# A change to a kernel

A Trainium2 kernel in raw Bass. Each change is traced through the code before it is run; then its result is given, and at the end why.

## The inputs

From the reference program:

~~~python
D_MODEL = 2048
BATCH = 1
SEQ = 256
DEPTH = 1
HEAD_DIM = 128
N_HEADS_DSA = 8
N_HEADS_MOBA = 8
KV_LATENT = 256
IDX_HEADS = 16
IDX_DIM = 64
DSA_TOPK_MAX = 256
MOBA_BLOCK = 256
MOBA_TOPK_MAX = 3
N_MEM = 256
N_HEADS_MEM = 4
D_FF = -(-8 * D_MODEL // (3 * 256)) * 256
ATTN_Q_BLOCK = 128
MOBA_Q_BLOCK = 64
DSA_WIDTH = N_HEADS_DSA * HEAD_DIM
MOBA_WIDTH = N_HEADS_MOBA * HEAD_DIM
MEM_WIDTH = N_HEADS_MEM * HEAD_DIM
SPLIT_SIZES = (DSA_WIDTH, KV_LATENT, IDX_HEADS * IDX_DIM, IDX_DIM, IDX_HEADS,
               MOBA_WIDTH, MOBA_WIDTH, MOBA_WIDTH, D_MODEL, D_MODEL)
IN_WIDTH = sum(SPLIT_SIZES)
ALPHA = (2.0 * DEPTH) ** 0.25
BETA = (8.0 * DEPTH) ** -0.25
LN_EPS = 1e-5
CHUNK = 64
Q_BLOCK = 128
N_HEADS = 4
BRANCH_W = N_HEADS * HEAD_DIM
N_BRANCH = 3
LEFT_CHUNKS = 8
BAND = (LEFT_CHUNKS + 1) * CHUNK
MAX_REL = 128
N_REL = 2 * MAX_REL + 1
QKVG_COLS = N_BRANCH * 4 * BRANCH_W
IN_COLS = QKVG_COLS + N_HEADS + N_BRANCH * D_MODEL
EPS = 1e-6
NEG = -1e30
def setup_inputs(seed=0):
    out = dict(first_inputs(seed))
    for name, value in second_inputs(seed + 1).items():
        if name != "x":
            out[name + "_2"] = value
    return out
def setup_inputs(seed=0):
    import zlib
    import numpy as np
    out = dict(_drawn_inputs(seed))
    spreads = {}
    factors = {'b_gate': 8.0,
     'kv_norm_g': 8.0,
     'idx_k_norm_g': 8.0,
     'idx_k_norm_b': 8.0,
     'norm_g_2': 7.067,
     'b_f_2': 64.0,
     'b_gate_2': 8.0,
     'qk_norm_g_2': 8.0}
    for name, (base, spread) in spreads.items():
        noise = np.random.default_rng([zlib.crc32(name.encode()), seed]).standard_normal(out[name].shape)
        drawn = base * np.exp(spread * noise) if base else spread * noise
        out[name] = __import__('jax').numpy.asarray(drawn.astype(out[name].dtype))
    for name, factor in factors.items():
        out[name] = (out[name] * factor).astype(out[name].dtype)
    return out
~~~

## The kernel

This version passes the check below. Parts that the changes do not touch are left out, as marked.

~~~python
from contextlib import ExitStack, contextmanager
import concourse.bass as bass
from concourse import mybir
F32 = mybir.dt.float32
F32R = mybir.dt.float32r
ACT = mybir.ActivationFunctionType
ALU = mybir.AluOpType
AX = mybir.AxisListType
ds = bass.ds
P = 128
S = 256
R = S // P
# ... lines 13 to 15 left out
NB = 512
# ... lines 17 to 20 left out
LAT, IDX_H, IDX_D = 256, 16, 64
# ... lines 22 to 44 left out
KIDX_W = IDX_D + IDX_H
FIRST_W = LAT + KIDX_W
# ... lines 47 to 60 left out
        self.engine, self.per, self.local, self.loop_at = engine, per, {}, None
        self.base = {name: 1 for names in TOKENS.values() for name in names}
    def value(self, name, back=0):
        fixed = self.base.get(name, 0) + self.local.get(name, 0) - back
        if self.loop_at is None:
            return fixed
        i, key = self.loop_at
        step = self.per.get((key, name), 0)
        assert fixed > 0 or step == 0 or self.per.get("counting"), (key, name, fixed)
        return fixed + i * step if step else fixed
    def next(self, name, n=1):
        self.local[name] = self.local.get(name, 0) + n
        return self.value(name)
    def mark(self, mark, name):
        self.per[("mark", mark)] = self.value(name)
    def at(self, mark):
        return self.per.get(("mark", mark), 1)
    @contextmanager
    def loop(self, eng, name, n):
        for k, v in self.local.items():
            self.base[k] = self.base.get(k, 0) + v
        self.local = {}
        key = (self.engine, name)
        with eng.Fori(0, n) as i:
            self.loop_at = (i, key)
            yield i
        self.loop_at = None
        for k, v in self.local.items():
            if self.per.get("counting"):
                self.per[(key, k)] = v
            assert self.per[(key, k)] == v
            self.base[k] = self.base.get(k, 0) + n * v
        self.local = {}
def some(value):
    return not isinstance(value, int) or value > 0
def two_blocks(nc, a, out, per):
    ctx = ExitStack()
    with ctx:
        def sb(name, shape, dt=F32):
            return ctx.enter_context(nc.sbuf_tensor("b_" + name, shape, dt))
        sems = {}
        def sem(name):
            if name not in sems:
                sems[name] = ctx.enter_context(nc.semaphore("s_" + name))
            return sems[name]
        stage = sb("stage", [P, SLOTS, GK, NB])
        w_hi = sb("w_hi", [P, SLOTS, GK, NB], F32R)
        w_lo = sb("w_lo", [P, SLOTS, GK, NB], F32R)
        x_hi = sb("x_hi", [P, KT, S], F32R)
        x_lo = sb("x_lo", [P, KT, S], F32R)
        vec_a = sb("vec_a", [P, D])
        vec_b = sb("vec_b", [P, D])
        ident = sb("ident", [P, P])
        ones = sb("ones", [P, P])
        causal = sb("causal", [P, CW])
        strict_t = sb("strict_t", [P, CW])
        lower = sb("lower", [P, P])
        nat = sb("nat", [P, R, NB])
        logits = sb("logits", [P, 2, NB])
        probs_t = sb("probs_t", [P, NB])
        aux_a = sb("aux_a", [P, NB])
        aux_b = sb("aux_b", [P, NB])
        q_st = sb("q_st", [P, S])
        v_st = sb("v_st", [P, R, HD])
        best8 = sb("best8", [P, 8])
        qk_g = sb("qk_g", [P, 4])
        bf_v = sb("bf_v", [P, H_B2])
        logf = sb("logf", [P, R, H_B2])
        f_a = sb("f_a", [P, R, H_B2])
        f_b = sb("f_b", [P, R, H_B2])
        c_q = sb("c_q", [P, R, H_B2])
        stats = sb("stats", [P, R, 4, 6])
        mv = sb("mv", [P, R, 2])
        sd = sb("sd", [P, R * 4])
        rstd = sb("rstd", [P, R * 4])
        ssq = sb("ssq", [P, R * 4])
        rms = sb("rms", [P, R])
        nmax = sb("nmax", [P, R])
        mem_max = sb("mem_max", [P, H_MEM, R])
        mem_sum = sb("mem_sum", [P, H_MEM, R])
# ... lines 141 to 146 stand in the diff
        (qi_st, relu_s, score, lat_nat, lat_t, kidx2, kidx_t, w_uk_st, bias_d, bias_m, w_idx, kv_g,
         ik_g, ik_b) = shared(
            ("qi_st", [P, 2, S], F32),
            ("relu_s", [P, CW], F32),
            ("score", [P, CW], F32),
            ("lat_nat", [P, R, LAT], F32),
            ("lat_t", [P, 2, S], F32),
            ("kidx2", [P, R, 2 * IDX_D], F32),
            ("kidx_t", [P, S], F32),
            ("w_uk_st", [P, LAT], F32),
            ("bias_d", [P, CW], F32),
            ("bias_m", [P, CW], F32),
            ("w_idx", [P, R, IDX_H], F32),
            ("kv_g", [P, LAT], F32),
            ("ik_g", [P, IDX_D], F32),
            ("ik_b", [P, IDX_D], F32),
        )
        bias4 = sb("bias4", [P, H_B2, CW], F32)
        silu_g = sb("silu_g", [P, R, NB], F32)
        upto = sb("upto", [P, R, S], F32)
        wf = sb("wf", [P, KT, H_B2], F32)
        wf2 = sb("wf2", [P, KT, 2 * H_B2], F32R)
        f_t = sb("f_t", [2 * H_B2, S], F32)
        g_col = sb("g_col", [P, KT], F32)
        sb("pad_small", [P, 1024])
        (qkm_t, vm, qi_t, qd_t, oh, ol, gate_a) = shared(
            ("qkm_t", [P, 2 * H_MOBA, S], F32), ("vm", [P, R, H_MOBA * HD], F32),
            ("qi_t", [P, IDX_H // 2, S], F32), ("qd_t", [P, H_DSA, S], F32),
            ("oh", [P, H_DSA, S], F32R), ("ol", [P, H_DSA, S], F32R), ("gate_a", [P, R, D], F32))
        (_, _, v_dsa) = shared(
            ("pad1", [P, 2 * H_MOBA, S], F32), ("pad2", [P, R, H_MOBA * HD], F32),
            ("v_dsa", [P, R, H_DSA * HD], F32))
        (_, gate_b) = shared(("pad", [P, 3 * 8 * S], F32), ("gate_b", [P, R, D], F32))
        x_res = sb("x_res", [P, R, D])
        (mem_nat, mem_hi, mem_lo, kmem_t, vmem) = shared(
            ("mem_nat", [P, R, D], F32), ("mem_hi", [P, KT, S], F32R), ("mem_lo", [P, KT, S], F32R),
            ("kmem_t", [P, H_MEM, S], F32), ("vmem", [P, R, H_MEM * HD], F32))
        (qmem_t, om_h, om_l) = shared(
            ("qmem_t", [P, H_MEM, S], F32), ("om_h", [P, H_MEM, S], F32R), ("om_l", [P, H_MEM, S], F32R))
        (ff_h, ff_l) = shared(("ff_h", [P, 4 * 4, S], F32R), ("ff_l", [P, 4 * 4, S], F32R))
        (q2_t, k2_t, v2, s2_t, y_h, y_l, gate2, merged2) = shared(
            ("q2_t", [P, H_B2, S], F32), ("k2_t", [P, H_B2, S], F32), ("v2", [P, R, BR_W], F32),
            ("s2_t", [P, H_B2, S], F32), ("y_h", [P, H_B2, S], F32R), ("y_l", [P, H_B2, S], F32R),
            ("gate2", [P, R, D], F32), ("merged2", [P, R, D], F32))
        lat_hi, lat_lo = oh[:, 0:2, :], ol[:, 0:2, :]
        x_in = gate_a
        ps = ctx.enter_context(nc.psum_tensor("b_ps", [P, 8, NB], F32))
        ACC, TP, SC, AUX, PT, OT = 0, 2, 4, 5, 6, 7
        MEM_SC, MEM_PT = (ACC, ACC + 1, SC, AUX), (PT, TP, TP + 1, PT)
        mem_exp = (logits[:, 0, :], logits[:, 1, :], nat[:, 0, :], nat[:, 1, :])
        mem_pt = (probs_t, aux_a, probs_t, aux_a)
        mem_out = [ps[:, bank, 0:S] for bank in (OT, ACC, OT, ACC)]
        ext = nc.dram_tensor("rel_ext", [H_B2, 2 * S - 1], F32).ap()
        block = ctx.enter_context(nc.Block())
        def flat(x):
            return x.rearrange("p a n -> p (a n)")
        def width(g):
            return NB if not isinstance(g, int) or g >= KT // GK else FIRST_W
        @block.sync
        def _(sp):
            c = Counts("sp", per)
            def group(w, row, col, n=NB):
                slot = c.local.get("g", 0) + (c.base.get("g", 0))
                slot %= SLOTS
                back = c.value("g", SLOTS - 1)
                if some(back):
                    sp.wait_ge(sem("lo_done"), back)
                for at, width_, to in ((col, n, 0),) if n == NB else ((C_LAT, LAT, 0), (C_KIDX, KIDX_W, LAT)):
                    src = w[row:row + GK * P, ds(at, width_)].rearrange("(t p) n -> p t n", p=P)
                    sp.dma_start(stage[:, slot, :, to:to + width_], src).then_inc(sem(f"landed{slot}"), 16)
                c.next("g")
            def blockw(w, row, col, kts=KT, n=NB):
                for j in range(kts // GK):
                    group(w, row + j * GK * P, col, n)
# ... lines 221 to 232 stand in the diff
            group(a["w_in"], 3 * GK * P, C_LAT, FIRST_W)
            x_chunk(2)
            x_chunk(3)
            for j in range(4, KT // GK):
                group(a["w_in"], j * GK * P, C_LAT, FIRST_W)
            blocks("q_idx", a["w_in"], 0, C_QIDX, 2)
            blocks("q_dsa", a["w_in"], 0, C_QDSA, 2)
            blocks("qk_m", a["w_in"], 0, C_QM, 4)
            for b in range(2):
                blockw(a["w_in"], 0, C_VM + b * NB)
            for b in range(H_DSA * HD // NB):
                slot = c.value("g") % SLOTS
                sp.wait_ge(sem("lo_done"), c.value("g", SLOTS - 1))
                src = a["w_uv"][b * 4 * LAT:(b + 1) * 4 * LAT, :].rearrange("(h t p) d -> t p h d", p=P, t=GK)
                for t in range(GK):
                    sp.dma_start(stage[:, slot, t, :].rearrange("p (h d) -> p h d", h=4), src[t])\
                      .then_inc(sem(f"landed{slot}"), 16)
                c.next("g")
            for gcol, wo in ((C_GA, a["w_o_dsa"]), (C_GB, a["w_o_moba"])):
                blocks(f"gate{gcol}", a["w_in"], 0, gcol, 4)
                blocks(f"up{gcol}", wo, 0, 0, 4, 8)
            blocks("w_out", a["w_out"], 0, 0, 4)
            for b in range(2):
                blockw(a["w_kv_mem"], 0, b * NB)
            blockw(a["w_q_mem"], 0, 0)
            for b in range(4):
                blockw(a["w_o_mem"], 0, b * NB, 4)
            for f0, nf in FFN_PARTS:
                with c.loop(sp, f"ffn_in{f0}", nf) as i:
                    blockw(a["w_ffn_in"], 0, (i + f0) * NB)
                    blockw(a["w_ffn_in"], 0, (i + f0) * NB + D_FF)
                if nf == 4:
                    blocks(f"ffn_out{f0}", a["w_ffn_out"], f0 * NB, 0, 4, 4 * nf)
                else:
                    with c.loop(sp, f"ffn_out{f0}", 2) as i:
                        for b in range(2):
                            blockw(a["w_ffn_out"], f0 * NB, (i * 2 + b) * NB, 4 * nf)
            for n in range(3):
                for b in range(4):
                    blockw(a["w_in_2"], 0, (4 * n + (0, 1, 3, 2)[b]) * BR_W)
                blocks(f"gate2_{n}", a["w_in_2"], 0, C_G2 + n * D, 4)
                with c.loop(sp, f"up2_{n}", 2) as i:
                    for b in range(2):
                        blockw(a["w_up_2"], n * BR_W, (i * 2 + b) * NB, 4)
            for b in range(4):
                blockw(a["w_out_2"], 0, b * NB)
            assert c.value("g") == N_GROUPS, (c.value("g"), N_GROUPS)
            for b in range(4):
                sp.wait_ge(sem("tile_out1"), c.at(f"final{b}"))
                sp.dma_start(out[:, b * NB:(b + 1) * NB].rearrange("(r p) n -> p r n", p=P),
                             x_res[:, :, b * NB:(b + 1) * NB]).then_inc(sem("out"), 16)
            sp.wait_ge(sem("out"), 16 * 4)
        @block.gpsimd
        def _(pool):
            c = Counts("pool", per)
            def load(dst, src, name, **how):
                pool.dma_start(dst, src, **how).then_inc(sem(name), 16)
            def rows(v):
                return v.partition_broadcast(P)
            pool.memset(ident[:, :], 0.0).then_inc(sem("pool_step"), 1)
            pool.wait_ge(sem("pool_step"), c.next("pool_step"))
            pool.affine_select(out=ident[:, :], in_=ident[:, :], compare_op=ALU.not_equal, fill=1.0,
                               base=0, pattern=[[-1, P]], channel_multiplier=1).then_inc(sem("ident"), 1)
            load(kv_g[:, :], rows(a["kv_norm_g"]), "small")
            load(ik_g[:, :], rows(a["idx_k_norm_g"]), "small")
            load(ik_b[:, :], rows(a["idx_k_norm_b"]), "small")
            pool.memset(ones[:, :], 1.0).then_inc(sem("pool_step"), 1)
            pool.wait_ge(sem("pool_step"), c.next("pool_step"))
            pool.memset(causal[:, :], 0.0).then_inc(sem("pool_step"), 1)
            pool.wait_ge(sem("pool_step"), c.next("pool_step"))
            pool.memset(strict_t[:, :], 0.0).then_inc(sem("pool_step"), 1)
            pool.wait_ge(sem("pool_step"), c.next("pool_step"))
            pool.memset(lower[:, :], 1.0).then_inc(sem("pool_step"), 1)
            pool.wait_ge(sem("pool_step"), c.next("pool_step"))
            pool.iota(bias_m[:, 0:P], pattern=[[1, P]], base=0, channel_multiplier=-1,
                      allow_small_or_imprecise_dtypes=True).then_inc(sem("pool_step"), 1)
            pool.wait_ge(sem("pool_step"), c.next("pool_step"))
            pool.iota(bias_m[:, P:CW], pattern=[[1, S]], base=-P, channel_multiplier=-1,
                      allow_small_or_imprecise_dtypes=True).then_inc(sem("pool_step"), 1)
            pool.wait_ge(sem("pool_step"), c.next("pool_step"))
# ... lines 313 to 362 left out
            def merge(name, merged, gate, tiles):
                with c.loop(pool, name, D // NB) as i:
                    cols = ds(i * NB, NB)
                    for r in range(R):
                        pool.wait_ge(sem(f"tile_out{r}"), i + tiles + 1)
                        ins = pool.tensor_tensor(merged[:, r, cols], merged[:, r, cols], gate[:, r, cols], ALU.add)
# ... lines 369 to 391 left out
            for m in range(3):
                pool.wait_ge(sem("norm_ready"), m + 1)
                for n in (2, 3):
                    cols = slice(n * NB, (n + 1) * NB)
                    for r in range(R):
                        x = x_res[:, r, cols]
# ... lines 398 to 400 left out
                    for r in range(R):
                        x = x_res[:, r, cols]
                        pool.wait_ge(sem("pool_step"), c.value("pool_step", 1))
                        pool.tensor_tensor(x, x, vec_a[:, cols], ALU.mult).then_inc(sem("pool_step"), 1)
                        c.next("pool_step")
                    for r in range(R):
                        x = x_res[:, r, cols]
                        pool.wait_ge(sem("pool_step"), c.value("pool_step", 1 - r))
                        ins = pool.tensor_tensor(x, x, vec_b[:, cols], ALU.add)
                    ins.then_inc(sem("late_chunk"), 1)
                pool.wait_ge(sem("chunk"), 3 * (m + 1))
                pool.wait_ge(sem("late_chunk"), 2 * (m + 1))
                if m < 2:
                    load(vec_a[:, :], rows(a["ln_g"][m + 1, :]), "vec")
                    load(vec_b[:, :], rows(a["ln_b"][m + 1, :]), "vec")
            load(vec_a[:, :], rows(a["b_gate_2"][0, 0:D]), "vec")
            pool.wait_ge(sem("ext"), 32)
            for n in range(3):
                pool.wait_ge(sem("tp_free"), c.at(f"q2_{n}"))
                pool.wait_ge(sem("tile_out1"), c.at(f"v2_{n}"))
                stage_heads(f"branch{n}", H_B2, q2_t if n < 2 else k2_t, v2)
                if n < 2:
                    pool.wait_ge(sem("tile_out1"), c.at(f"gates2_{n}"))
                    load(vec_a[:, :], rows(a["b_gate_2"][0, (n + 1) * D:(n + 2) * D]), "vec")
                if n == 0:
                    pool.wait_ge(sem("s_read"), c.at("forget"))
                    for h in range(H_B2):
                        for lo, hi in TILE_COLS:
                            src = bass.AP(tensor=ext.tensor, offset=ext.offset + h * (2 * S - 1) + P,
                                          ap=[[1, P], [1, hi - lo]])
                            load(bias4[:, h, lo:hi], src, "rel")
                else:
                    merge(f"merge{n}", merged2, gate2, c.at(f"ups{n}"))
                    c.mark(f"summed_b{n}", "summed")
        @block.tensor
        def _(pe):
            c = Counts("pe", per)
            mm, T = nc.tensor.matmul, nc.tensor.transpose
            def group(kt, first, last, hi, lo, n=NB):
                slot = (c.base.get("g", 0) + c.local.get("g", 0)) % SLOTS
                pe.wait_ge(sem("lo_done"), c.next("lo_done"))
                for r in range(R):
                    if first and some(c.value(f"tile_out{r}")):
                        pe.wait_ge(sem(f"tile_out{r}"), c.value(f"tile_out{r}"))
                    for t in range(GK):
                        rows = slice(r * P, (r + 1) * P)
                        for k, (x, w) in enumerate(((hi, w_hi), (hi, w_lo), (lo, w_hi))):
                            ins = mm(ps[:, ACC + r, 0:n], x[:, kt + t, rows], w[:, slot, t, 0:n],
                                     start=first and t == 0 and k == 0, stop=last and t == GK - 1 and k == 2)
                    if r == 1:
                        ins.then_inc(sem("w_used"), 1)
                    elif last:
                        ins.then_inc(sem("tile0_done"), 1)
                c.next("g")
            def weights(kts=KT, hi=x_hi, lo=x_lo, n=NB, hook=None, before=None):
                groups = kts // GK
                for j in range(groups):
                    if before:
                        before(j)
                    group(j * GK, j == 0, j == groups - 1, hi, lo, n)
                    if hook:
                        hook(j)
                for r in range(R):
                    c.next(f"tile_out{r}")
            def turn(ready):
                pe.wait_ge(sem("tp_free"), c.value("tp_free"))
                for r in range(R):
                    ready(r)
                    for j in range(4):
                        ins = T(ps[:, TP + j // 2, (j % 2) * S + r * P:(j % 2) * S + (r + 1) * P],
                                nat[:, r, j * P:(j + 1) * P], ident[:, :])
                        if r == 1 and j % 2:
                            ins.then_inc(sem("tp_done"), 1)
                c.next("tp_free", 2)
            def left(r):
                pe.wait_ge(sem(f"tile_out{r}"), c.value(f"tile_out{r}"))
            def nat_ready(r):
                if r == 0:
                    pe.wait_ge(sem("nat_ready"), c.next("nat_ready"))
            def feed_batch(src, t):
                for kk in range(2):
                    for r in range(R):
                        ins = T(ps[:, TP + t % 2, kk * S + r * P:kk * S + (r + 1) * P],
                                src[:, r, (2 * t + kk) * P:(2 * t + kk + 1) * P], ident[:, :])
                ins.then_inc(sem("tp_done"), 1)
                c.next("tp_free")
            def feed_weights(src, ready, **how):
                pe.wait_ge(sem("tp_free"), c.value("tp_free"))
                for t in range(2):
# ... lines 490 to 495 stand in the diff
                def after(j):
                    if j + 2 < KT // 2:
                        ready(j + 2)
                        feed_batch(src, j + 2)
                    if last:
                        last(j)
                weights(before=before, hook=after, **how)
            def normed(m):
                def by_chunk(t):
                    if t < 3:
                        pe.wait_ge(sem("chunk"), 3 * m + t + 1)
                    elif t in (4, 6):
                        pe.wait_ge(sem("late_chunk"), 2 * m + t // 2 - 1)
                return by_chunk
            def scores(pairs):
                pe.wait_ge(sem("s_read"), c.value("s_read"))
                for t, (lo, hi) in enumerate(TILE_COLS):
                    for k, (q, keys) in enumerate(pairs):
                        ins = mm(ps[:, SC, lo:hi], q[:, t * P:(t + 1) * P], keys(hi - lo),
                                 start=k == 0, stop=k == len(pairs) - 1)
                ins.then_inc(sem("s_done"), 1)
                c.next("s_read")
            def turn_probs():
                pe.wait_ge(sem("p_ready"), c.next("p_ready"))
                pe.wait_ge(sem("pt_ready"), c.value("pt_ready"))
                for j in range(3):
                    ins = T(ps[:, PT, j * P:(j + 1) * P], logits[:, 0, j * P:(j + 1) * P], ident[:, :])
                ins.then_inc(sem("t_done"), 1)
                c.next("pt_ready")
            def weigh(bank, col, v0, v1):
                mm(ps[:, bank, col:col + S], v0, probs_t[:, 0:S], start=True, stop=False)
                return mm(ps[:, bank, col + P:col + S], v1, probs_t[:, S:CW], start=False, stop=True)
            def outputs():
                pe.wait_ge(sem("pt_ready"), c.value("pt_ready"))
                pe.wait_ge(sem("o_free"), c.value("o_free"))
                pe.wait_ge(sem("v_staged"), c.next("v_staged"))
                weigh(OT, 0, v_st[:, 0, :], v_st[:, 1, :]).then_inc(sem("o_done"), 1)
                c.next("o_free")
# ... lines 534 to 543 stand in the diff
            pe.wait_ge(sem("tp_free"), c.value("tp_free"))
            pe.wait_ge(sem("nat_ready"), c.next("nat_ready", 2))
            for r in range(R):
                T(ps[:, TP, r * P:(r + 1) * P], kidx2[:, r, :], ident[:, :])
            T(ps[:, TP, S:S + P], kidx2[:, 0, :], ident[:, :]).then_inc(sem("tp_done"), 1)
            for r in range(R):
                for ct in range(2):
                    ins = T(ps[:, TP + 1, ct * S + r * P:ct * S + (r + 1) * P],
                            lat_nat[:, r, ct * P:(ct + 1) * P], ident[:, :])
            ins.then_inc(sem("tp_done"), 1)
            c.next("tp_free", 2)
            with c.loop(pe, "q_dsa", 2):
                weights()
                turn(left)
            with c.loop(pe, "qk_m", 4):
                pe.wait_ge(sem("qi_staged"), c.next("qi_staged"))
                def index_head(j):
                    if j % 2:
                        return
                    n = j // 2
                    half = slice((n % 2) * IDX_D, (n % 2 + 1) * IDX_D)
                    pe.wait_ge(sem("idx_read"), c.value("idx_read"))
                    for t, (lo, hi) in enumerate(TILE_COLS):
                        ins = mm(ps[:, AUX, lo:hi], qi_st[half, n // 2, t * P:(t + 1) * P],
                                 kidx_t[half, 0:hi - lo], start=True, stop=True)
                    ins.then_inc(sem("idx_done"), 1)
                    c.next("idx_read")
                weights(hook=index_head)
                turn(left)
            for b in range(2):
                weights()
            pe.wait_ge(sem("idx_read"), c.value("idx_read"))
            pe.wait_ge(sem("lat_lo"), 1)
            for b in range(H_DSA * HD // NB):
                weights(kts=GK, hi=lat_hi, lo=lat_lo)
            with c.loop(pe, "dsa", 4) as i:
                def query_latent(h):
                    pe.wait_ge(sem("uk"), c.next("uk", 16))
                    pe.wait_ge(sem("x_ready"), c.value("x_ready"))
                    for ct in range(2):
                        ins = mm(ps[:, AUX, ct * S:(ct + 1) * S], w_uk_st[:, ct * P:(ct + 1) * P],
                                 qd_t[:, ds(h, 1), :], start=True, stop=True)
                    ins.then_inc(sem("x_done"), 1)
                    c.next("x_ready")
                def lat_scores():
                    pe.wait_ge(sem("x_ready"), c.value("x_ready"))
                    scores([(aux_a[:, ct * S:(ct + 1) * S], lambda n, ct=ct: lat_t[:, ct, 0:n])
                            for ct in range(2)])
                def dsa(j):
                    if j == 0:
                        query_latent(i * 2)
                    elif j == 1:
                        lat_scores()
                    elif j == 2:
                        query_latent(i * 2 + 1)
                    elif j == 3:
                        turn_probs()
                    elif j == 4:
                        outputs()
                        lat_scores()
                    elif j == 6:
                        turn_probs()
                    elif j == 7:
                        outputs()
                weights(hook=dsa)
            pe.wait_ge(sem("o_free"), c.value("o_free"))
            with c.loop(pe, "up_a", 4):
                weights(kts=8, hi=oh, lo=ol)
            km_t = qkm_t[:, H_MOBA:, :]
            with c.loop(pe, "moba", 4) as i:
                def head_scores(h, keys):
                    pe.wait_ge(sem("q_staged"), c.next("q_staged"))
                    scores([(q_st, lambda n: keys[:, ds(h, 1), 0:n])])
                def moba(j):
                    if j in (0, 3):
                        head_scores(i * 2 + (j == 3), km_t)
                    if j in (2, 5):
                        turn_probs()
                    if j in (3, 6):
                        outputs()
# ... lines 624 to 638 left out
            feed_weights(gate_a, merged_by("summed1"))
# ... lines 640 to 642 left out
            feed_weights(mem_nat, lambda t: None, hi=mem_hi, lo=mem_lo)
            turn(left)
            weights(hi=mem_hi, lo=mem_lo)
            feed_weights(x_res, normed(0))
# ... lines 647 to 657 left out
            def mem_turn(h):
                pe.wait_ge(sem("p_ready"), c.next("p_ready"))
                for kt in range(2):
                    for r in range(R):
                        ins = T(ps[:, MEM_PT[h], kt * S + r * P:kt * S + (r + 1) * P],
                                mem_exp[h][:, r * S + kt * P:r * S + (kt + 1) * P], ident[:, :])
# ... lines 664 to 681 left out
            for f0, nf in FFN_PARTS:
                if f0 == 0:
                    feed_weights(x_res, normed(1))
# ... lines 685 to 708 left out
            for n in range(3):
                def turn_at_3(j):
                    if j == 3:
                        turn(nat_ready)
                    if n == 0 and j == 4:
                        pe.wait_ge(sem("f_nat"), 1)
                        for r in range(R):
                            ins = T(ps[:, AUX, S + r * 8:S + (r + 1) * 8], f_t[:, r * P:(r + 1) * P],
                                    ident[0:2 * H_B2, 0:2 * H_B2])
# ... lines 718 to 739 left out
                if n == 0:
                    feed_weights(x_res, normed(2), hook=forget_logits)
# ... lines 742 to 779 left out
            feed_weights(merged2, merged_by("summed_b2"))
# ... lines 781 to 783 left out
        def _(act):
# ... lines 785 to 797 left out
                   .then_inc(sem("hi"), 1)
                c.next("hi")
            def weights(kts=KT, hook=None):
                groups = kts // GK
                for j in range(groups):
                    for _ in range(1 if groups == 1 else 2 if j == 0 else 0 if j == groups - 1 else 1):
# ... lines 804 to 838 left out
            def feed_weights(dst, scale=None, hook=None):
                for t in range(2):
                    hi_batch(dst[:, 2 * t:2 * t + 2, :], t, scale)
                def after(j):
                    if j + 2 < KT // 2:
                        hi_batch(dst[:, 2 * j + 4:2 * j + 6, :], j + 2, scale)
                    if hook:
                        hook(j)
                weights(hook=after)
# ... lines 848 to 861 left out
            def out_hi(dst):
                act.wait_ge(sem("o_done"), c.next("o_done"))
                act.activation(dst, ps[:, OT, 0:S], ACT.Copy).then_inc(sem("oh_done"), 1)
# ... lines 865 to 870 left out
            for _ in range(AHEAD):
# ... lines 872 to 906 left out
            with c.loop(act, "dsa", 4) as i:
# ... lines 908 to 911 left out
                def dsa(j):
                    if j in (0, 2):
                        aux_out(aux_a, "s_done")
                    elif j in (1, 4):
# ... lines 916 to 919 left out
                    elif j in (3, 6):
                        probs_out("o_done")
                    elif j == 7:
# ... lines 923 to 948 left out
            feed_weights(x_hi)
# ... lines 950 to 953 left out
            feed_weights(mem_hi)
# ... lines 955 to 961 left out
            feed_weights(x_hi)
# ... lines 963 to 987 left out
            def hidden(feeding=False, hook=None):
                if feeding:
                    feed_weights(x_hi)
# ... lines 991 to 1036 left out
            for n in range(3):
# ... lines 1038 to 1040 left out
                if n == 0:
                    feed_weights(x_hi, g_col, squares)
# ... lines 1043 to 1094 left out
            feed_weights(x_hi)
# ... lines 1096 to 1100 left out
        def _(dve):
# ... lines 1102 to 1107 left out
                dve.wait_ge(sem("hi"), c.next("hi"))
# ... lines 1109 to 1112 left out
            def weights(kts=KT, hook=None):
                groups = kts // GK
                for j in range(groups):
                    for _ in range(1 if groups == 1 else 2 if j == 0 else 0 if j == groups - 1 else 1):
# ... lines 1117 to 1156 left out
            def feed_weights(hi, lo, scale=None, norm=None):
                def batch(t):
                    lo_batch(hi[:, 2 * t:2 * t + 2, :], lo[:, 2 * t:2 * t + 2, :], t, scale)
                if norm:
                    norm(0)
                for t in range(2):
                    batch(t)
                if norm:
                    norm(1)
                weights(hook=lambda j: batch(j + 2) if j + 2 < KT // 2 else None)
# ... lines 1167 to 1192 left out
            def out_lo(hi, lo):
                dve.wait_ge(sem("oh_done"), c.next("oh_done"))
                c.next("o_done")
                dve.tensor_tensor(lo, ps[:, OT, 0:S], hi.bitcast(F32), ALU.subtract).then_inc(sem("o_free"), 1)
# ... lines 1197 to 1207 left out
            def gated(gate, merged, i, add):
                dve.wait_ge(sem("gate_ready"), c.next("gate_ready"))
                cols = ds(i * NB, NB)
                for r in range(R):
                    tile_done(r)
                    dst = gate if add else merged
                    dve.tensor_tensor(dst[:, r, cols], ps[:, ACC + r, :], gate[:, r, cols], ALU.mult)\
                       .then_inc(sem(f"tile_out{r}"), 1)
                    c.next(f"tile_out{r}")
            def residual(i, alpha, stat):
                cols = ds(i * NB, NB)
                for r in range(R):
                    tile_done(r)
                    x = x_res[:, r, cols]
# ... lines 1222 to 1224 left out
                    if stat:
                        dve.wait_ge(sem(f"tile_out{r}"), c.value(f"tile_out{r}"))
                        dve.bn_stats(flat(stats[:, r, ds(i, 1), :]), x_res[:, r, cols]).then_inc(sem("dve_step"), 1)
                        dve.wait_ge(sem("dve_step"), c.next("dve_step"))
            def centre(cols):
                for r in range(R):
                    x = x_res[:, r, cols]
                    dve.scalar_tensor_tensor(out=x, in0=x, scalar=mv[:, r, 0:1], in1=vec_a[:, cols],
                                             op0=ALU.subtract, op1=ALU.mult).then_inc(sem("dve_step"), 1)
                    c.next("dve_step")
            def rescale(cols):
                for r in range(R):
                    x = x_res[:, r, cols]
                    dve.wait_ge(sem("dve_step"), c.value("dve_step", 1 - r))
                    ins = dve.scalar_tensor_tensor(out=x, in0=x, scalar=rstd[:, r:r + 1], in1=vec_b[:, cols],
                                                   op0=ALU.mult, op1=ALU.add)
                ins.then_inc(sem("chunk"), 1)
            def norm_root(vecs):
# ... lines 1243 to 1248 left out
                centre(slice(0, NB // 2))
# ... lines 1250 to 1252 left out
                rescale(slice(0, NB // 2))
            def norm_chunk(n):
                cols = slice(NB // 2, NB) if n == 0 else slice(NB, 2 * NB)
                centre(cols)
                rescale(cols)
# ... lines 1258 to 1263 left out
            for _ in range(AHEAD):
                split()
            for r in range(R):
# ... lines 1267 to 1269 left out
                dve.tensor_scalar(w_idx[:, r, :], ps[:, ACC + r, LAT + IDX_D:FIRST_W],
# ... lines 1271 to 1315 left out
            def small_norms(j):
                if j == 1:
                    key_moments()
                elif j == 2:
                    latent_squares()
                elif j == 4:
                    keys_normed()
                elif j == 6:
# ... lines 1324 to 1356 left out
            def take8(t, rounds):
                lo, hi = TILE_COLS[t]
                for _ in range(rounds):
# ... lines 1360 to 1427 left out
            feed_weights(x_hi, x_lo)
# ... lines 1429 to 1434 left out
            feed_weights(mem_hi, mem_lo)
# ... lines 1436 to 1444 left out
            feed_weights(x_hi, x_lo)
# ... lines 1446 to 1476 left out
            def hidden(feeding=False, hook=None):
                if feeding:
                    feed_weights(x_hi, x_lo, norm=norm_chunk)
# ... lines 1480 to 1532 left out
            for n in range(3):
                if n == 0:
                    feed_weights(x_hi, x_lo, g_col, norm_chunk)
# ... lines 1536 to 1575 left out
                def v_hook(j):
# ... lines 1577 to 1600 left out
                    if n == 1 and j >= 4:
# ... lines 1602 to 1611 left out
                        for _, hi in TILE_COLS:
# ... lines 1613 to 1624 left out
                with c.loop(dve, f"branch{n}", 4) as i:
# ... lines 1626 to 1656 left out
                    def both(j):
                        (soft if n < 2 else stick)(j)
                        if j == 5:
                            dve.wait_ge(sem("o_done"), c.next("o_done"))
                            dve.tensor_tensor(aux_a[:, 0:S], ps[:, OT, 0:S], flat(s2_t[:, ds(i, 1), :]),
# ... lines 1662 to 1678 left out
            feed_weights(x_hi, x_lo)
# ... lines 1680 to 1702 left out
def kernel(**inputs):
# ... lines 1704 to 1706 left out
    shapes = {k: s for k, (_, s) in _INS.items()}
# ... lines 1708 to 1715 left out
~~~

## The check

Each version is built for the chip and then run in the instruction-level simulator with its race detector on. The run must end, and the outputs must be finite and agree with the reference within bounds. A version can fail by a data race, a semaphore race, a deadlock, NaN or inf, wrong values, a read of memory that it has not written, or a refusal by the build. The simulator fills memory that was never written with NaN and refuses most reads of bytes that still belong to an earlier tile.

## Change 1, to the kernel above

~~~diff
--- before.py
+++ after.py
@@ -141,6 +141,7 @@
         mem_inv = sb("mem_inv", [P, H_MEM, R])
         rsum = sb("rsum", [P, R])
         rinv = sb("rinv", [P, R])
+        sb("align", [P, 112])
         def shared(*shapes):
             with ExitStack() as own:
                 return [own.enter_context(nc.sbuf_tensor("b_" + n, s, t)) for n, s, t in shapes]
@@ -221,12 +222,13 @@
             def blocks(name, w, row, col, count, kts=KT):
                 with c.loop(sp, name, count) as i:
                     blockw(w, row, col + i * NB, kts)
-            def x_chunk(n):
-                cols = slice(n * NB, (n + 1) * NB)
+            def x_chunk(n, lo=0, hi=NB):
+                cols = slice(n * NB + lo, n * NB + hi)
                 sp.dma_start(x_in[:, :, cols], a["x"][:, cols].rearrange("(r p) n -> p r n", p=P))\
-                  .then_inc(sem(f"x_in{n}"), 16)
-            x_chunk(0)
+                  .then_inc(sem(f"x_in{n}" if lo == 0 else "x_in0b"), 16)
+            x_chunk(0, 0, NB // 2)
             group(a["w_in"], 0, C_LAT, FIRST_W)
+            x_chunk(0, NB // 2, NB)
             group(a["w_in"], GK * P, C_LAT, FIRST_W)
             x_chunk(1)
             group(a["w_in"], 2 * GK * P, C_LAT, FIRST_W)
@@ -490,6 +492,9 @@
                     ready(t)
                     feed_batch(src, t)
                 last = how.pop("hook", None)
+                warm = how.pop("warm", None)
+                if warm:
+                    warm()
                 def before(j):
                     issued = min(j + 2, KT // 2)
                     pe.wait_ge(sem("tp_free"), c.value("tp_free", issued - j - 1))
@@ -534,10 +539,16 @@
             for name in TOKENS["pe"]:
                 pe.nop().then_inc(sem(name), 1)
             pe.wait_ge(sem("ident"), 1)
+            def keep_warm(n):
+                for _ in range(n):
+                    T(ps[:, OT, 0:P], ident[:, :], ident[:, :])
             def x_landed(t):
-                if t % 2 == 0:
+                if t == 1:
+                    pe.wait_ge(sem("x_in0b"), 16)
+                elif t % 2 == 0:
                     pe.wait_ge(sem(f"x_in{t // 2}"), 16)
-            feed_weights(x_in, x_landed, n=FIRST_W)
+            keep_warm(12)
+            feed_weights(x_in, x_landed, n=FIRST_W, warm=lambda: keep_warm(10))
             with c.loop(pe, "q_idx", 2):
                 weights()
                 turn(left)
~~~

### Trace

1. The hunks, in order.
 - Hunk 1 adds `sb("align", [P, 112])`: 448 bytes per partition, never accessed, placed after `rinv` and before every `shared` group.
 - Hunk 2 gives `x_chunk` a column range. Chunk 0 now goes as two DMAs, columns 0:256 on semaphore `x_in0` and columns 256:512 on a new one, `x_in0b`, with the first weight group between them.
 - Hunk 3 makes PE's `feed_weights` pop a `warm` callable and call it after the first two `feed_batch` calls.
 - Hunk 4 adds `keep_warm(n)`, n transposes of `ident` into `ps[:, OT, 0:P]` (bank 7), changes `x_landed`, and passes `warm=` in the first feed.

2. Space. Does 448 bytes more still fit? NB=512, S=256 and R=2 are printed; KT=16, CW=384 and GK=2 are implied by D=2048, by TILE_COLS and by eight hooks per KT. SLOTS is in a line left out.
 - Large fixed tensors: x_hi and x_lo 32768, vec_a and vec_b 16384, ident/ones/causal/strict_t/lower 4608, nat 4096, logits 4096, probs_t 2048, aux_a and aux_b 4096, q_st and v_st 2048. Sum 70144.
 - Small ones from best8 to rinv: 624 bytes raw, 768 if each is rounded to 32.
 - bias4 6144, silu_g 4096, upto 2048, wf 256, wf2 512, f_t 1024, g_col 64, pad_small 4096: 18240.
 - `shared` closes its own stack, so its groups overlay. The gate_a group is 16384+8192·5+16384 = 73728. x_res plus the mem group is 16384+57344 = 73728, and x_res plus the q2 group is the same.
 - Total without the weight slots: 70144+768+18240+73728 = 162880. Each slot costs 3·4096 = 12288.

3. With SLOTS=4 the slots take 49152, giving 212032; the change makes it 212480. The Trainium skill on SBUF gives 224 KiB less 16 KiB of DMA scratch, 208 KiB or 212992. That leaves a few hundred bytes. SLOTS=5 would not have fitted before the change, and SLOTS=3 leaves much more. Is the 32-byte rounding right? The start of the large groups becomes 49152+70144+768+18240+448 = 138752 = 271·512. Counted from the first tensor, that is an exact multiple of 512, which agrees with that rounding. The sum fits under this count.

4. Does the pad break an overlay? The first shared group (17024 bytes) starts at the same address as bias4 and ends inside the 18240 bytes that finish with pad_small. All of these come after `align`, so they shift by the same 448, which is a multiple of 32. The overlays of gate_a, x_res, mem_nat, `pad`/gate_b and v_dsa likewise keep their relative positions. No pair of buffers changes its overlap.

5. `x_chunk` calls. `x_chunk(0, 0, 256)` gives `cols = slice(0, 256)`, name `x_in0`. `x_chunk(0, 256, 512)` has lo=256, hence `x_in0b`, `slice(256, 512)`. `x_chunk(1)` has lo=0, hence `x_in1`, 512:1024; chunks 2 and 3 likewise. Source and destination each have 2 blocks of 256 columns per partition, so the shapes agree. The union 0:2048 of `x_in` is written once.

6. Can sync stall before it issues `x_in0b`? In `group`, `back = c.value("g", SLOTS - 1)` for the first group is 0−3 with four slots, and `some` is false, so nothing is waited for. The next call is the second half. With g4 the wait is for `lo_done` ≥ 1, which concerns weight splitting and is after all x chunks that PE needs first. No cycle with the new DMA is created.

7. Who reads `x_in`, and behind which wait? `feed_batch(src, t)` reads columns (2t)·128 to (2t+2)·128, that is 256t to 256t+256.
 - t=0: columns 0:256, `t % 2 == 0` waits `x_in0` ≥ 16.
 - t=1: columns 256:512, waits `x_in0b` ≥ 16, which exactly covers that half.
 - t=2: 512:768, waits `x_in1`. t=3: 768:1024, no wait, covered by t=2's wait earlier on PE.
 - t=6: 1536:1792, waits `x_in3`; t=7 is covered by it.
 `x_in0` gets only one DMA, so 16 means the full first half; `x_in0b` likewise. The Trainium skill on DMA says only the full 16 means all data landed and that sharing one semaphore between DMAs in flight is unsafe for a wait that counts only the first of them; here each half has its own. Any other wait on `x_in0` would be in lines left out.

8. `how.pop("warm", None)`. The call passes `n=FIRST_W, warm=lambda...`. `hook` and `warm` are popped before `weights(before=before, hook=after, **how)`, so only `n` remains. Other callers get None and skip. `keep_warm` is defined before the call. Neither warm call touches a counter of `c`, so both counting passes and the loop assertions see the same numbers.

9. Operands of `T(ps[:, OT, 0:P], ident[:, :], ident[:, :])`: fp32 SBUF to fp32 PSUM, 128×128, 512 bytes in one bank. `ident` is written by pool's `memset` and `affine_select`; the latter increments `ident`, and `pe.wait_ge(sem("ident"), 1)` stands just before. The read is of finished data.

10. Bank 7: can another engine be on it meanwhile? The printed readers of OT are `out_hi` behind `o_done`, `out_lo` behind `oh_done`, and the branch's `tensor_tensor` behind `o_done`. The first `o_done` that these readers wait for, past the opening nop's, is raised by `weigh`, a later PE instruction in the dsa loop. The Trainium skill on TensorE says MATMULs start and complete in program order, so by then the 22 transposes have landed. Left-out lines of ACT and DVE could use OT, but nothing printed does so this early.

11. Does the leftover in bank 7 harm later sums? fp32 transposes set `has_written`. The first `weigh` is `start=True` over 0:S, which clears the bank's bits and overwrites; the second adds to P:S, as intended. `mem_out` also uses OT, later and on the same queue. The repeated writes to the same 128 columns are successive PE writes in order.

12. Does the warm call break the TP handshake? It sits between `feed_batch(1)` and `before(0)`; it touches neither TP nor `tp_free`, and its transposes carry no increment. ACT takes batches 0 and 1 behind `tp_done` as before, and DVE takes them behind ACT's `hi_t`. The first matmul is only delayed.

13. Weighing. No certain fault appears. The riskiest new access is the read of columns 256:512 by batch 1, closed by `pe.wait_ge(sem("x_in0b"), 16)`; next come bank 7, closed by PE order, and the few hundred bytes of space left, which depend on the unprinted SLOTS. The forecast is that the version passes.

Verdict before the run: it passes the check (chance of passing: 92 in 100).

### Result

The version passed the check. It also gave the right result on a Trainium2 chip.

## Why change 1 passed

A near version failed with a semaphore race:

~~~text
SemaphoreRace: PE (I-2449) waits for semaphore $100 s_x_in0 >= 16, which can be met by SP (I-52) (incremented it to 16) and also by SP (I-55) (incremented it to 32): on hardware the wait may pass after either.
~~~

From that version to this one:

~~~diff
--- before.py
+++ after.py
@@ -226,5 +226,5 @@
                 cols = slice(n * NB + lo, n * NB + hi)
                 sp.dma_start(x_in[:, :, cols], a["x"][:, cols].rearrange("(r p) n -> p r n", p=P))\
-                  .then_inc(sem(f"x_in{n}"), 16)
+                  .then_inc(sem(f"x_in{n}" if lo == 0 else "x_in0b"), 16)
             x_chunk(0, 0, NB // 2)
             group(a["w_in"], 0, C_LAT, FIRST_W)
@@ -544,6 +544,6 @@
                     T(ps[:, OT, 0:P], ident[:, :], ident[:, :])
             def x_landed(t):
-                if t < 2:
-                    pe.wait_ge(sem("x_in0"), 16 * (t + 1))
+                if t == 1:
+                    pe.wait_ge(sem("x_in0b"), 16)
                 elif t % 2 == 0:
                     pe.wait_ge(sem(f"x_in{t // 2}"), 16)
~~~

The risk is PE reading `x_in` before a half-chunk has landed. Chunk 0 now arrives as two DMAs from `sp`, with only a weight group between their issues, so both can be in flight at once. The passing version names the semaphore by half: `f"x_in{n}" if lo == 0 else "x_in0b"`. Each semaphore gets one DMA, and 16 can only mean that half is complete. `x_landed(0)` waits `x_in0` before columns 0:256 and `x_landed(1)` waits `x_in0b` before columns 256:512.

The near version kept `f"x_in{n}"` for both halves and waited `16 * (t + 1)`. The message shows the wait of PE (I-2449) for `s_x_in0 >= 16`, which SP (I-52) brings to 16 and SP (I-55) to 32. These are likely the two halves of chunk 0, since they are the only DMAs that raise that semaphore in the printed lines. The rule comes from the message: a wait must not be one that an increment it did not count can also meet, unless that increment is ordered after the wait or after the increments that the wait counted. The Trainium skill on DMA gives the hardware reason: the 16 engines finish separately, so early increments of the second DMA can fill the count while the first half is partly stale.

The warm transposes stay safe because bank 7 is next used, in the printed lines, by a later PE `weigh` with `start=True`.

The trace in hindsight. Step 7 decided it: it pairs each 256-column read it lists with the wait that covers it (its own, or for t=3 and t=7 the one before) and states that sharing one semaphore between DMAs in flight is unsafe for a wait that counts only the first of them, which is exactly the near version's fault. The sums recount: 70144, 768, 18240, 73728, total 162880, and 212480 with four slots. Steps 3 and 6 rested on `SLOTS`, which is not printed; the pass settles that the space fits, not that there are four slots. Step 10 left open whether unseen lines touch bank 7 early; the checker reported no race there, and the chip run gave the right result.

To carry over. When one DMA load is split into two that can be in flight together, check that each piece raises its own semaphore and that each reader waits on the piece it reads, or that the readers wait for the full count of both pieces; a wait for 16 on a semaphore both pieces raise does not show that the first has landed.
